# A change to a kernel

A Trainium2 kernel in raw Bass. Each change is traced through the code before it is run; then its result is given, and at the end why.

## The inputs

From the reference program:

~~~python
D_MODEL = 1024
BATCH = 1
SEQ = 256
DEPTH = 1
DEC_BATCH = 8
DEC_SEQ = 8
PAST_LEN = 2048
PAGE_SIZE = 128
N_META = 16
D_MIX = D_MODEL
C_A = D_MIX // 2
HEAD_A = 64
H_A = C_A // HEAD_A
C_B = D_MIX - C_A
CONV_W = 31
D_DECAY_LORA = 64
D_AAA_LORA = 64
D_GATE_LORA = 128
SHIFT_COLS = 3 * C_A + D_DECAY_LORA + D_AAA_LORA + D_GATE_LORA
IN_COLS = SHIFT_COLS + 2 * C_B
N_EXPERTS = 32
TOP_K = 4
D_FF = D_MODEL
SWIGLU_LIMIT = 7.0
SWIGLU_ALPHA = 1.702
MOE_BLOCK = 128
RMS_EPS = 1e-5
LN_EPS = 1e-5
GN_EPS = 64e-5
kernel_name = "rwkv7_conformer_conv_moe_hybrid_step"
~~~

The reference program's inputs, by name, type and shape:

~~~text
x_prompt: float32 [1, 256, 1024]
x_sample: float32 [8, 8, 1024]
state_wkv: float32 [1, 8, 8, 64, 64]
state_shift: float32 [1, 8, 1792]
state_conv: float32 [1, 8, 30, 512]
meta_tokens: float32 [16, 1024]
norm_mix: float32 [1, 1024]
w_in: float32 [1, 1024, 2816]
tshift_mu: float32 [1, 1792]
decay_w0: float32 [1, 512]
decay_w2: float32 [1, 64, 512]
iclr_a0: float32 [1, 512]
iclr_a2: float32 [1, 64, 512]
gate_g2: float32 [1, 128, 512]
k_k: float32 [1, 512]
k_a: float32 [1, 512]
r_k: float32 [1, 8, 64]
lnx_w: float32 [1, 512]
lnx_b: float32 [1, 512]
glu_b: float32 [1, 1024]
dw_weight: float32 [1, 31, 512]
dw_bias: float32 [1, 512]
conv_ln_w: float32 [1, 512]
conv_ln_b: float32 [1, 512]
w_out: float32 [1, 1024, 1024]
norm_ffn: float32 [1, 1024]
w_router: float32 [1, 1024, 32]
b_router: float32 [1, 32]
w_gate: float32 [1, 32, 1024, 1024]
b_gate: float32 [1, 32, 1024]
w_up: float32 [1, 32, 1024, 1024]
b_up: float32 [1, 32, 1024]
w_down: float32 [1, 32, 1024, 1024]
b_down: float32 [1, 32, 1024]
norm_final: float32 [1024]
~~~

## The kernel

This version passes the check below. Parts that the changes do not touch are left out, as marked.

~~~python
from contextlib import ExitStack
import concourse.bass as bass
from concourse import mybir
ALU = mybir.AluOpType
ACT = mybir.ActivationFunctionType
AX = mybir.AxisListType
F32 = mybir.dt.float32
BF16 = mybir.dt.bfloat16
I32 = mybir.dt.int32
U32 = mybir.dt.uint32
P = 128
DM = 1024
KC = DM // P
# ... lines 14 to 18 left out
TILES = [(0, 128), (128, 128), (256, NT - 256)]
# ... lines 20 to 35 left out
C = 64
# ... lines 37 to 44 left out
def build(nc, a):
    ctx = ExitStack()
    with ctx:
# ... lines 48 to 57 left out
        bank = ctx.enter_context(nc.psum_tensor("bank", [P, 8, 512], F32))
# ... lines 59 to 79 left out
        def b3(ap, n):
            return ap.unsqueeze(2).broadcast_to([ap.shape[0], ap.shape[1], n])
        def b2(ap, n):
            return ap.unsqueeze(1).broadcast_to([ap.shape[0], n, ap.shape[1]])
# ... lines 84 to 98 left out
        bias2 = take(2, DM, dt=BF16)
        cursor[0] = bias_at + 3 * CA
        expert_row = take(NE)
        gffn = take(KC)
# ... lines 103 to 131 left out
        def load_unit(sp, t):
# ... lines 133 to 138 left out
            else:
                u = OUT_ORDER[t - UNITS_IN]
                src = a["w_out"][0].rearrange("(c p) n -> p c n", p=P)[:, 2 * u:2 * u + 2, :]
                sp.dma_start(slot(t, DM), src).then_inc(unit_landed[slot_no(t)], 16)
# ... lines 143 to 153 left out
        xt = take(3, DM)
# ... lines 155 to 176 left out
        junk = [flat(v)[:, 0:DM] for v in (rT, kT, vT)]
# ... lines 178 to 206 left out
        a_index = {cb: i for i, cb in enumerate(cb for cb in order if cb < NBA)}
        at_block = {cb: n for n, cb in enumerate(order)}
# ... lines 209 to 217 left out
        def load_vectors(eng, first, last):
            for k in range(first, last):
# ... lines 220 to 225 left out
        with nc.Block() as block:
# ... lines 227 to 275 left out
            def _(act):
# ... lines 277 to 351 left out
                for t, (t0, n) in enumerate(TILES):
# ... lines 353 to 415 left out
            def _(pe):
                M = nc.tensor
                pe.wait_ge(R["consts_done"], 1)
                def idle_product(n):
                    for _ in range(n):
                        mm = M.matmul(bank[:, 6, 384:512], ones, ones, start=True, stop=True)
                    return mm
                idle_product(4)
                pe.wait_ge(R["g_in"], 16)
                M.transpose(bank[:, 7, 400:400 + KC], vrow[0:KC, 0, :], ident[0:KC, 0:KC]).then_inc(R["g_turned"], 1)
                idle_product(2)
                for i, (t0, n) in enumerate(TILES):
                    pe.wait_ge(x_in[i], 32 if i != 1 else 16)
                    for c in range(KC):
                        if i == 0 and c == KC - 1:
                            pe.wait_ge(R["g_copied"], 1)
                        mm = M.transpose(bank[:, c, t0:t0 + n], xt[0:n, i, P * c:P * c + P], ident[0:n, 0:n])
# ... lines 433 to 435 left out
                for i, (t0, n) in enumerate(TILES):
                    mm = M.matmul(bank[:, 7, t0:t0 + n], ones[0:n, :], rdiag[0:n, i, 0:n], start=True, stop=True)
                mm.then_inc(R["rbc_done"], 1)
                pe.wait_ge(R["xkeep_ready"], 2)
                idle_product(2).then_inc(R["idle_done"], 1)
# ... lines 441 to 479 left out
                for t, (t0, n) in enumerate(TILES):
                    M.matmul(bank[0:n, 4 + t, :], lor_tanh[:, t0:t0 + n], loraw[0:65, 0, :], start=True, stop=True)\
# ... lines 482 to 495 left out
                def cumulate(j):
                    for t, (t0, n) in enumerate(TILES):
                        w = 2 * (t // 2)
                        M.matmul(bank[:, 4 + 2 * (j % 2), t0:t0 + n], LDtok[0:n, t, P * j:P * j + P],
                                 cmask[0:n, w + 1, 0:n], start=True, stop=True)
                        mm = M.matmul(bank[:, 5 + 2 * (j % 2), t0:t0 + n], LDtok[0:n, t, P * j:P * j + P],
# ... lines 502 to 569 left out
            def _(dve):
# ... lines 571 to 582 left out
                for i, (t0, n) in enumerate(TILES):
# ... lines 584 to 591 left out
                V.tensor_scalar(small[:, 0:3], small[:, 8:11], 1.0 / DM, RMS_EPS, ALU.mult, ALU.add)\
# ... lines 593 to 595 left out
                V.tensor_tensor(rdiag, b2(ident, 3), b3(small[:, 12:15], P), ALU.mult).then_inc(R["rdiag_ready"], 1)
# ... lines 597 to 651 left out
                def conv_steps():
                    for k, (h, tap, r) in enumerate((h, tap, r) for h in range(2) for tap in range(CW) for r in range(2)):
# ... lines 654 to 810 left out
        S = {n: lsem("scan_" + n) for n in names}
        plan = [(l, p) for l in range(1, 6) for p in range(NP3) if l <= max(LAST[2 * p], LAST[2 * p + 1])]
        number = {x: k for k, x in enumerate(plan)}
        plan_t = [(l, p) for l, p in plan if l < max(LAST[2 * p], LAST[2 * p + 1])]
        number_t = {x: k for k, x in enumerate(plan_t)}
# ... lines 816 to 842 left out
        def scan_pool(pool):
# ... lines 844 to 857 left out
            s4 = seq4.unsqueeze(1).unsqueeze(3).broadcast_to([P, NPAIR, 4, HD])
            T.tensor_tensor(Kx, Ktok[2][:, 1].unsqueeze(2).broadcast_to([P, NPAIR, 4, HD]), s4, ALU.mult)
            T.tensor_tensor(Bx, Btok[2][:, 1].unsqueeze(2).broadcast_to([P, NPAIR, 4, HD]), s4, ALU.mult)\
                .then_inc(S["kx_ready"], 1)
            T.tensor_tensor(diagG, identc.unsqueeze(1).unsqueeze(1).broadcast_to([P, NPAIR, NSEQ, HD]),
                            eL[:, :, SM + SL - 1:NT:SL].unsqueeze(3).broadcast_to([P, NPAIR, NSEQ, HD]), ALU.mult)\
# ... lines 864 to 903 left out
        def scan_pe(pe):
            M = nc.tensor
            def turn(b, p, srcs):
                for q in range(2):
                    n = SZ[2 * p + q]
                    src, ts = srcs[q]
                    for j in range(NPAIR):
                        for i in range(2):
                            mm = M.matmul(bank2(b)[64 * i:64 * i + n, q, j, :], src[64 * i:64 * i + 64, j, ts:ts + n],
                                          ident[64 * i:64 * i + 64, 64 * i:64 * i + 64], start=True, stop=True)
                return mm
            M.transpose(bank[0:NBA * (1 + NSEQ), 7, 0:P], lastc[:, :], ident).then_inc(S["last_turned"], 1)
            for p in range(NP3):
                turn(3 + p, p, [(vT, CH[2 * p]), (vT, CH[2 * p + 1])]).then_inc(S["v_turned"], 1)
            for p in range(NP3):
# ... lines 919 to 923 left out
                turn(0, p, [(kT, CH[2 * p]), (Khat, 0) if p == 2 else (kT, CH[2 * p + 1])])\
                    .then_inc(S["kt_turned"], 1)
                turn(1, p, [(bT, CH[2 * p]), (Bhat, 0) if p == 2 else (bT, CH[2 * p + 1])])\
# ... lines 927 to 1026 left out
            def each(b, lhs, rhs, n_out, n_free, first, last):
                for j in range(NPAIR):
                    for i in range(2):
                        mm = M.matmul(bank1(b)[64 * i:64 * i + n_out, j, 0:n_free], lhs(i, j), rhs(i, j),
                                      start=(first and j == 0), stop=(last and j == NPAIR - 1))
# ... lines 1032 to 1114 left out
        def scan_dve(dve):
# ... lines 1116 to 1120 left out
            g_end = eL[:, :, SM + SL - 1:NT:SL].unsqueeze(3).broadcast_to([P, NPAIR, NSEQ, SL])
# ... lines 1122 to 1125 left out
            for p in range(NP3):
                for q in range(2):
                    w = int(2 * p + q == 5)
                    dve.wait_ge(S["sk_done"], 2 * p + q + 1)
                    V.tensor_tensor(MK[p][:, q], bankw(2 + q),
                                    msel[:, w].unsqueeze(1).broadcast_to([P, NPAIR, 2, C]), ALU.mult)\
# ... lines 1132 to 1162 left out
            for c in range(5):
# ... lines 1164 to 1170 left out
                g_end = eL[:, :, ts + n - 1:ts + n].broadcast_to([P, NPAIR, C])
# ... lines 1172 to 1178 left out
        h = at_word(0, 3, DM)
# ... lines 1180 to 1182 left out
        xT = at_word(3072, 4, 2, C)
# ... lines 1184 to 1187 left out
        xg = at_word(5504, 512)
# ... lines 1189 to 1195 left out
        fin = at_word(8000, 3, DM)
        acc = at_word(13440, 3, DM)
        xTk = at_word(13440, KC, NT)
        gfin = at_word(16512, DM)
# ... lines 1200 to 1204 left out
        lg4 = at_word(30336, NT)
        sq4 = at_word(30848, NT)
        ycg = at_word(31184, 4, NT)
        gT32 = at_word(31744, NT)
        Pm0 = at_word(32080, 3, C)
        Pg = at_word(32080, 3, 2, C)
        Pm = at_word(32528, 3, C)
        esel = at_word(32720, C, dt=BF16)
        rk = at_word(32752, 3)
        over = [7424]
        def bit(*shape, dt=F32):
            n = 1
            for d in shape:
                n *= d
            v = at_word(over[0], *shape, dt=dt)
            over[0] += (n + 1) // 2 if dt == BF16 else n
            assert over[0] <= 8000
            return v
        logits = bit(3, NE)
        best = bit(3, 8)
        left = bit(3, NE)
        top = bit(3, 8)
        ex = bit(3, NE)
        esum = bit(3)
        erec = bit(3)
        mask = bit(3, NE, dt=BF16)
        cnt, extra, incA, incB, exc = bit(NE), bit(NE), logits[:, 0, :], logits[:, 1, :], logits[:, 2, :]
        eps = small[:, 48:49]
        eps_fin = small[:, 49:50]
        F = {n: lsem("f_" + n) for n in [
            "x_in", "bias_raw", "wr_in", "gffn_in", "gfin_in", "bias_in",
            "ysum_done", "ysum_ready", "ymean_done", "y_centered", "y_squared", "yvar_done", "yroot_ready", "yinv_ready", "ybc_done",
# ... lines 1237 to 1243 stand in the diff
            "pgt_ready", "cmb_done", "cmb_read", "mstep", "pstep", "eps_set", "fin_sq", "fin_root", "fin_ready", "over_added"]}
        BIG = 2 * UNIT
        EU, NSLOT, GROUP = 6, 8, 4
        NGROUP = NE // GROUP
        PER = EU * GROUP
        landed = [lsem(f"big_landed{i}") for i in range(NSLOT)]
        last_landed = lsem("last_landed")
        extra_landed = lsem("extra_landed")
        second = [at_word(29824, 2, DM), at_word(0, 2, DM)]
        BIG_SLOT = [0, 1, 4, 5, 6, 2, 3, 7]
        FREED_BY = [0, 0, 0, 0, 0, UNITS_IN + 2, UNITS_IN + 4, UNITS_IN + 4]
        def counter(it, group=1, r=0):
            def at(m, c):
                return it * (group * m) + (r * m + c)
            return at
        def place(k, shift=1):
            return (k - shift) % NSLOT
        def unit_tile(s):
            s = BIG_SLOT[s]
            v = in_ring(BIG * s, BIG, 1)[:, :, 0] if s < 4 else at_word(EXT_AT[s - 4], BIG)
            return v.rearrange("p (c n) -> p c n", n=DM)
        def unit_src(e, n):
            w = a[("w_gate", "w_up", "w_down")[n // 2]][0][bass.ds(e, 1)]
            return w.rearrange("o (u p q) n -> u p (o q) n", u=2, q=4)[n % 2]
        def start_unit(sp, e, k, s):
            sp.dma_start(unit_tile(s), unit_src(e, k % EU)).then_inc(landed[s], 16)
        CMB_BANKS = [5, 4, 3, 2, 6, 7]
        ACC_BANKS = [[6, 7, 6], [0, 1, 2]]
        def out_rows(cc):
            t = UNITS_IN + OUT_ORDER.index(cc // 2)
            return slot(t, DM)[:, cc % 2, :]
        def project_z(pe, d, first=4, last=8):
            if d == 0 and first == 4:
# ... lines 1277 to 1281 left out
            for cc in range(first, last):
                mm = nc.tensor.matmul(bank[:, (d + 1) % 2, 0:NT], out_rows(cc)[:, P * d:P * d + P], zT[:, cc - 4, :],
                                      start=(cc == 4), stop=(cc == 7))
                if d == KC - 1 and cc == 5:
                    mm.then_inc(unit_used, 1)
            if last == 8:
                mm.then_inc(F["zp_done"], 1)
        def over_blocks(eng, body, after):
            n_over = eng.value_load(blocktab[0:1, NBLK:NBLK + 1], min_val=0, max_val=NOVER)
            with eng.If(n_over > 0):
                with eng.Fori(NE, NE + NOVER) as it:
                    with eng.If(n_over > it - NE):
                        body(it)
                after()
        fin_junk = at_word(8000 + 3 * DM, DM)
        with nc.Block() as block:
            @block.sync
            def _(sp):
                scan_sp(sp)
                sp.wait_ge(S["st_done"], 4)
                sp.wait_ge(S["e_ready"], len(plan))
                sp.dma_start(flat(xTk), xt_dram).then_inc(F["x_in"], 16)
                sp.wait_ge(S["w_done"], 5)
                sp.dma_start(wr, a["w_router"][0].rearrange("(c p) e -> p c e", c=KC)).then_inc(F["wr_in"], 16)
                sp.dma_start(brow, a["b_router"].broadcast_to([P, NE])).then_inc(F["wr_in"], 16)
                sp.dma_start(gffn2, a["norm_ffn"][0].rearrange("(c p) -> p c", c=KC),
                             allow_slow_non_contiguous=True).then_inc(F["wr_in"], 16)
                for u in range(2):
                    sp.dma_start(gffn.rearrange("p (q h) -> p h q", q=4)[:, u],
                                 a["norm_ffn"][0].rearrange("(u p q) -> u p q", u=2, q=4)[u],
                                 allow_slow_non_contiguous=True).then_inc(F["gffn_in"], 16)
                sp.wait_ge(F["zp_copied"], 1)
                sp.dma_start(a["wkv_prompt"][0, 0].rearrange("(j h) v k -> (h v) j k", h=2), zpT)\
                    .then_inc(out_stored, 16)
                for i, nm in enumerate(("b_gate", "b_up")):
# ... lines 1317 to 1324 stand in the diff
                for s in range(NSLOT):
                    k = s + 1 if s else 0
                    if s == 7:
                        sp.wait_ge(F["acc_turned"], 6)
                        for half in range(2):
                            sp.dma_start(second[half], unit_src(0, 1)[:, 2 * half:2 * half + 2, :])\
                                .then_inc(extra_landed, 16)
                    if s == 5:
                        sp.wait_ge(F["bias_split"], 1)
                        for b in range(3):
                            for q in range(4):
                                sp.dma_start(bias2[NE * b:NE * b + NE, :, 256 * q:256 * q + 256],
                                             bpart[b][NE * q:NE * q + NE, :, :]).then_inc(F["bias_in"], 16)
                    if FREED_BY[s]:
                        sp.wait_ge(unit_used, FREED_BY[s])
                    start_unit(sp, k // EU, k, s)
                sp.wait_ge(F["ssq_done"], 2)
                for q in range(4):
                    sp.dma_start(bdown[NE * q:NE * q + NE, :], a["b_down"][0][:, 512 * (q % 2):512 * (q % 2) + 512])\
                        .then_inc(F["bdown_in"], 16)
                for k in range(NSLOT + 1, PER):
                    sp.wait_ge(unit_used, UPRE + (k - NSLOT + 1 if k > NSLOT + 1 else 1))
                    start_unit(sp, k // EU, k, place(k))
                with sp.Fori(1, NGROUP - 1) as it:
                    for k in range(PER):
                        sp.wait_ge(unit_used, it * PER + (UPRE + k - NSLOT + 1))
                        start_unit(sp, it * GROUP + k // EU, k, place(k))
                for k in range(PER):
                    sp.wait_ge(unit_used, (NGROUP - 1) * PER + (UPRE + k - NSLOT + 1))
                    if k < PER - 1:
                        start_unit(sp, NE - GROUP + k // EU, k, place(k))
                    else:
                        for half, s in ((0, landed[place(k)]), (1, last_landed)):
# ... lines 1358 to 1363 stand in the diff
                    for n in range(EU):
                        start_unit(sp, e, n, n)
                sp.wait_ge(F["tab_ready"], 1)
                def again():
                    sp.wait_ge(F["fin_ready"], 6)
                over_blocks(sp, body, again)
                for i in range(3):
                    sp.wait_ge(F["fin_ready"], i + 1)
                    if i == 0:
                        sp.dma_start(a["y_prompt"][0, 0:P - META, :], fin[META:P, 0, :]).then_inc(out_stored, 16)
                    elif i == 1:
                        sp.dma_start(a["y_prompt"][0, P - META:2 * P - META, :], fin[:, 1, :])\
                            .then_inc(out_stored, 16)
                    else:
                        sp.dma_start(a["y_prompt"][0, 2 * P - META:SEQ, :], fin[0:META, 2, :])\
                            .then_inc(out_stored, 16)
                        sp.dma_start(a["y_sample"].rearrange("s t d -> (s t) d"), fin[META:META + NSA, 2, :])\
                            .then_inc(out_stored, 16)
                sp.wait_ge(out_stored, 16 * (stores[0] + 5 + 4))
            @block.gpsimd
            def _(pool):
                scan_pool(pool)
                T = nc.gpsimd
                pool.wait_ge(F["x_in"], 16)
                for d in range(KC):
                    pool.wait_ge(F["zp_ready"], d + 1)
                    T.tensor_tensor(x2T[:, d, :], x2T[:, d, :], xTk[:, d, :], ALU.add).then_inc(F["zx_ready"], 1)
                pool.wait_ge(F["yT_ready"], 4)
                pool.wait_ge(F["bias_raw"], 16 * 8)
                pstep = chain(pool, F["pstep"])
                pstep(T.tensor_copy(bpart[0], brq))
                pstep(T.tensor_tensor(brq, brq, bpart[0], ALU.subtract))
                pstep(T.tensor_copy(bpart[1], brq))
# ... lines 1397 to 1399 left out
            def _(act):
# ... lines 1401 to 1409 left out
                act.wait_ge(F["ysum_done"], 1)
                A.copy(yrstd, bank[:, 4, 0:NT]).then_inc(F["ysum_ready"], 1)
                take_z(1)
                for j in range(4):
                    act.wait_ge(F["y_centered"], j + 1)
                    A.activation(ysq[:, j, :], yT[:, j, :], ACT.Square).then_inc(F["y_squared"], 1)
                take_z(2)
                take_z(3)
                act.wait_ge(F["yvar_done"], 1)
                act.wait_ge(F["eps_set"], 1)
                A.activation(yrstd, bank[:, 2, 0:NT], ACT.Sqrt, bias=eps, scale=1.0 / HD)\
                    .then_inc(F["yroot_ready"], 1)
                for d in range(4, KC):
                    take_z(d)
                def take_acc(hb, i):
                    n = TILES[i][1]
                    act.wait_ge(F["acc_turned"], 3 * hb + i + 1)
                    A.copy(acc[0:n, i, 512 * hb:512 * hb + 512], bank[0:n, ACC_BANKS[hb][i], :])\
                        .then_inc(F["acc_ready"], 1)
                for d in range(KC):
                    act.wait_ge(F["x2_ready"], d + 1)
                    if d == 4:
                        act.wait_ge(F["ssq_done"], 1)
                    A.activation(xsq[:, d % 4, :], x2T[:, d, :], ACT.Square).then_inc(F["xsq_ready"], 1)
                    if d >= 5:
                        take_acc(0, d - 5)
                act.wait_ge(F["ssq_done"], 2)
                A.copy(sq4, bank[:, 5, 0:NT]).then_inc(F["sq4_ready"], 1)
                act.wait_ge(F["ms_ready"], 1)
                A.activation(small[:, 20:23], small[:, 16:19], ACT.Sqrt).then_inc(F["rms_ready"], 1)
                for i in range(3):
                    take_acc(1, i)
                def take_rows(n):
# ... lines 1443 to 1449 stand in the diff
                act.wait_ge(unit_used, UPRE + 2)
                for i, (t0, n) in enumerate(TILES):
                    A.activation(h[0:n, i, :], acc[0:n, i, :], ACT.Identity, scale=small[0:n, 28 + i:29 + i])\
                        .then_inc(F["h_ready"], 1)
                def sigmoid(at):
                    act.wait_ge(F["t1_ready"], at(1, 1))
                    A.activation(sg, t1, ACT.Sigmoid, scale=ALPHA).then_inc(F["sg_ready"], 1)
                def take_act(at):
                    act.wait_ge(F["a_turned"], at(1, 1))
                    A.copy(aT.rearrange("p m h s -> p (m h s)"), bank[:, 4, :]).then_inc(F["aT_ready"], 1)
                    act.wait_ge(F["pgt_done"], at(1, 1))
                    A.copy(PgT.rearrange("p i t -> p (i t)")[:, 0:NT], bank[:, 3, 0:NT]).then_inc(F["pgt_ready"], 1)
                def take_down(at):
                    act.wait_ge(unit_used, at(EU, UPRE + EU))
                    A.copy(ys, bank[:, 2, :]).then_inc(F["ys_ready"], 1)
# ... lines 1465 to 1471 stand in the diff
                        A.copy(gT32, bank[:, 6, 0:NT]).then_inc(F["gt_ready"], 1)
# ... lines 1473 to 1479 stand in the diff
                for r in range(GROUP):
                    body(counter(0, GROUP, r), first=(r == 0))
                with act.Fori(1, NGROUP - 1) as it:
                    for r in range(GROUP):
                        body(counter(it, GROUP, r))
                for r in range(GROUP):
                    body(counter(NGROUP - 1, GROUP, r), last=(r == GROUP - 1))
                act.wait_ge(F["eps_set"], 1)
                A.activation(small[:, 50:51], eps_fin, ACT.Sqrt)
                def norm(i):
                    n = TILES[i][1]
                    A.activation(fin_junk[0:n, :], acc[0:n, i, :], ACT.Square, accum_out=small[0:n, 40 + i:41 + i])\
                        .then_inc(F["fin_sq"], 1)
                def root(i, k):
                    n = TILES[i][1]
                    act.wait_ge(F["fin_sq"], k)
                    A.activation(small[0:n, 36 + i:37 + i], small[0:n, 40 + i:41 + i], ACT.Sqrt,
                                 bias=eps_fin[0:n, :], scale=1.0 / DM).then_inc(F["fin_root"], 1)
                for i in range(3):
                    act.wait_ge(F["cmb_read"], 6 * (NE - 1) + 2 * i + 2)
                    norm(i)
                    root(i, i + 1)
                act.wait_ge(F["tab_ready"], 1)
                def again():
                    act.wait_ge(F["over_added"], 1)
                    for i in range(3):
                        norm(i)
                        root(i, 4 + i)
                over_blocks(act, over_body, again)
            @block.tensor
            def _(pe):
                scan_pe(pe)
                M = nc.tensor
# ... lines 1513 to 1560 left out
                def turn_rows(hb):
                    for i, (t0, n) in enumerate(TILES):
                        if hb == 0 and i == 2:
                            pe.wait_ge(F["acc_ready"], 1)
                        for c in range(4):
                            mm = M.transpose(bank[0:n, ACC_BANKS[hb][i], c * P:c * P + P], x2T[:, 4 * hb + c, t0:t0 + n],
# ... lines 1567 to 1591 left out
                for i, (t0, n) in enumerate(TILES):
                    mm = M.matmul(bank[0:n, 6, NE * i:NE * i + NE], lg4[:, t0:t0 + n], expert_row,
# ... lines 1594 to 1596 left out
                for i, (t0, n) in enumerate(TILES):
                    mm = M.matmul(bank[0:n, 6, NE * 3 + i:NE * 3 + i + 1], sq4[:, t0:t0 + n], ones[:, 0:1],
                                  start=True, stop=True)
                mm.then_inc(F["ssum_done"], 1)
                turn_rows(1)
                def idle_product(n):
                    for hb in range(n):
                        M.matmul(bank[64 * (hb % 2):64 * (hb % 2) + 64, 4, :], ones[:, 0:C], acc[:, 0, 0:512],
                                 start=True, stop=True)
                pe.wait_ge(F["acc_ready"], 5)
                idle_product(2)
                pe.wait_ge(F["mask_ready"], 1)
                for i, (t0, n) in enumerate(TILES):
                    o = bank[:, 3, NE * i:NE * i + NE]
                    for k in range(i):
                        M.matmul(o, onesbf, mask[:, k, :], start=(k == 0), stop=False)
                    M.matmul(o, tribf[0:n, :], mask[0:n, i, :], start=(i == 0), stop=True)
                for i, (t0, n) in enumerate(TILES):
                    mm = M.matmul(bank[:, 3, NE * 3:NE * 4], onesbf[0:n, :], mask[0:n, i, :],
                                  start=(i == 0), stop=(i == 2))
                mm.then_inc(F["rank_done"], 1)
                idle_product(2)
                def gather(rows, sel):
                    for i, (t0, m) in enumerate(TILES):
                        for hb in range(2):
                            mm = M.matmul(bank[64 * hb:64 * hb + 64, 5, :], sel[0:m, i, :],
                                          rows[0:m, i, 512 * hb:512 * hb + 512], start=(i == 0), stop=(i == 2))
                    mm.then_inc(F["gat_done"], 1)
                def turn(src, b):
                    for m in range(4):
                        mm = M.transpose(bank[:, b, m * P:m * P + P], src.rearrange("t (p q) -> t q p", q=4)[:, m, :], ident)
                    return mm
                def product(at, k0, b, tokens, w3, over, final=False, first=False):
                    for u in range(2):
                        r, base, shift = over
                        k = EU * r + k0 + u
# ... lines 1633 to 1638 stand in the diff
                            pe.wait_ge(landed[0], 16)
                        else:
                            pe.wait_ge(landed[s], base + 16 * ((k - shift) // NSLOT + 1))
                        for c in range(4):
                            cc = 4 * u + c
                            w = second[c // 2][:, c % 2, :] if in_extra else unit_tile(s)[:, c, :]
                            if final and u == 1 and c == 2:
                                pe.wait_ge(last_landed, 16)
                            for hb in range(2):
                                mm = M.matmul(bank[64 * hb:64 * hb + 64, b, :], tokens(cc),
                                              w[:, 512 * hb:512 * hb + 512], start=(cc == 0),
                                              stop=(w3 == 2 and cc == KC - 1))
                        mm.then_inc(unit_used, 1)
                    if w3 == 0:
                        pe.wait_ge(F["esel_ready"], at(1, 1))
                    if w3 < 2:
                        for hb in range(2):
                            mm = M.matmul(bank[64 * hb:64 * hb + 64, b, :], esel[0:3 * NE, :],
                                          bias2[0:3 * NE, w3, 512 * hb:512 * hb + 512], start=False, stop=True)
                    return mm
                def next_rows(at):
                    pe.wait_ge(F["p_ready"], at(1, 1))
                    gather(h, Pm)
                def turn_act(at):
                    pe.wait_ge(F["act_ready"], at(1, 1))
                    turn(sw, 4).then_inc(F["a_turned"], 1)
                def turn_p(at):
                    pe.wait_ge(F["pg_ready"], at(1, 1))
                    for i, (t0, m) in enumerate(TILES):
# ... lines 1668 to 1674 stand in the diff
                def down(at, over, final=False):
                    pe.wait_ge(F["aT_ready"], at(1, 1))
                    product(at, 4, 2, lambda cc: aT[:, cc % 4, cc // 4, :], 2, over, final)
                def combine(at, biased=False):
                    pe.wait_ge(F["ys_ready"], at(1, 1))
                    pe.wait_ge(F["pgt_ready"], at(1, 1))
                    if biased:
                        pe.wait_ge(F["gt_ready"], 1)
                        pe.wait_ge(F["bdown_in"], 16 * 4)
                        for k, bk in enumerate(CMB_BANKS):
                            g, (t0, m) = k % 4, TILES[k // 2]
                            M.matmul(bank[0:m, bk, :], gT32[NE * g:NE * g + NE, t0:t0 + m], bdown[NE * g:NE * g + NE, :],
                                     start=True, stop=False)
                    for k, bk in enumerate(CMB_BANKS):
                        i, hb = k // 2, k % 2
                        t0, m = TILES[i]
                        M.matmul(bank[0:m, bk, :], PgT[64 * hb:64 * hb + 64, i, 0:m], ys[64 * hb:64 * hb + 64, :],
                                 start=not biased, stop=True).then_inc(F["cmb_done"], 1)
                def body(it, r, first=False, second=False, last=False):
                    at = counter(it, GROUP, r)
                    before = counter(it, GROUP, r - 1)
                    over = (r, it * (16 * PER // NSLOT), 1)
                    gate_up(at, over, first)
                    if not first:
                        if not second:
                            pe.wait_ge(F["cmb_read"], before(6, 0))
                        combine(before, biased=second)
                        pe.wait_ge(F["cmb_read"], before(6, 1))
                    if first:
                        pe.wait_ge(F["h_ready"], 3)
                    if not last:
                        next_rows(counter(it, GROUP, r + 1))
                    if not first:
                        pe.wait_ge(F["cmb_read"], before(6, 2))
                    turn_act(at)
                    if not first:
# ... lines 1711 to 1717 stand in the diff
                            g, i = k % 4, k // 2
                            t0, m = TILES[i]
                            mm = M.matmul(bank[NE * g:NE * g + NE, 6, t0:t0 + m], gates[0:m, i, :], ident[0:m, 0:m],
                                          start=True, stop=True)
                        mm.then_inc(F["gt_turned"], 1)
                    if not first:
                        pe.wait_ge(F["cmb_read"], before(6, 4))
                    down(at, over, final=last)
                def over_body(it):
                    at = counter(it)
# ... lines 1728 to 1734 stand in the diff
                    turn_p(at)
                    down(at, over)
# ... lines 1737 to 1747 stand in the diff
                with pe.Fori(1, NGROUP - 1) as it:
                    for r in range(GROUP):
                        body(it, r)
                for r in range(GROUP):
                    body(NGROUP - 1, r, last=(r == GROUP - 1))
                pe.wait_ge(F["cmb_read"], 6 * (NE - 1))
                combine(counter(NE - 1))
                pe.wait_ge(F["tab_ready"], 1)
                over_blocks(pe, over_body, lambda: None)
            @block.vector
            def _(dve):
                scan_dve(dve)
                V = nc.vector
                link = chain(dve, F["dstep"])
                dve.wait_ge(out_stored, 16 * stores[0])
                V.memset(eps, GN_EPS)
                V.memset(eps_fin, RMS_EPS).then_inc(F["eps_set"], 1)
                for j in range(4):
                    dve.wait_ge(F["ymean_done"], j + 1)
                    V.scalar_tensor_tensor(yT[:, j, :], bank[:, 4 + j, 0:NT], -1.0 / HD, yT[:, j, :],
                                           ALU.mult, ALU.add).then_inc(F["y_centered"], 1)
                for j in range(4):
                    dve.wait_ge(F["y_centered"], j + 1)
                    V.scalar_tensor_tensor(ycg[:, j, :], yT[:, j, :], vecA[:, V_LW + j:V_LW + j + 1], gT[:, j, :],
                                           ALU.mult, ALU.mult)
                for j in range(4):
                    last = V.scalar_tensor_tensor(bonT[:, j, :], bonT[:, j, :], vecA[:, V_LB + j:V_LB + j + 1],
                                                  gT[:, j, :], ALU.add, ALU.mult)
                link(last)
                dve.wait_ge(F["yroot_ready"], 1)
                V.reciprocal(yrstd, yrstd).then_inc(F["yinv_ready"], 1)
                dve.wait_ge(F["wr_in"], 48)
                V.tensor_tensor(wr, wr, b3(gffn2, NE), ALU.mult).then_inc(F["wrg_ready"], 1)
# ... lines 1781 to 1799 left out
                for i, n in ((0, P), (1, P), (2, TILES[2][1])):
                    last = V.tensor_scalar(small[0:n, 16 + i:17 + i], bank[0:n, 6, NE * 3 + i:NE * 3 + i + 1],
                                           1.0 / (32 * DM), RMS_EPS, ALU.mult, ALU.add)
                last.then_inc(F["ms_ready"], 1)
                dve.wait_ge(F["rms_ready"], 1)
                V.reciprocal(small[:, 28:31], small[:, 20:23]).then_inc(F["rstd_ready"], 1)
                dve.wait_ge(F["rstd_ready"], 1)
                dve.wait_ge(F["logits_done"], 1)
                for i in range(3):
                    last = V.scalar_tensor_tensor(logits[:, i, :], bank[:, 6, NE * i:NE * i + NE],
                                                  small[:, 28 + i:29 + i], brow, ALU.mult, ALU.add)
                link(last)
                for i in range(3):
                    last = V.max(out=best[:, i, :], in_=logits[:, i, :])
                link(last)
                link(V.tensor_copy(top[:, :, 0:TOPK], best[:, :, 0:TOPK]))
                for i in range(3):
                    last = V.match_replace(out=left[:, i, :], in_to_replace=top[:, i, :], in_values=logits[:, i, :],
                                           imm_value=-3.0e38)
                link(last)
                V.tensor_tensor(mask, left, logits, ALU.not_equal).then_inc(F["mask_ready"], 1)
                V.tensor_tensor(ex, logits, best[:, :, 0:1].broadcast_to([P, 3, NE]), ALU.subtract)\
                    .then_inc(F["top_ready"], 1)
                dve.wait_ge(F["rank_done"], 1)
                link(V.scalar_tensor_tensor(rankm, bank[:, 3, 0:3 * NE].rearrange("p (i e) -> p i e", e=NE), 1.0,
                                            mask, ALU.add, ALU.mult))
                for i, (t0, m) in enumerate(TILES):
                    last = V.tensor_scalar(Pm0[0:m, i, :], slot_iota[0:m, :], rankm[0:m, i, 0:1],
                                           small[0:m, 28 + i:29 + i], ALU.is_equal, ALU.mult)
                last.then_inc(F["p_ready"], 1)
                V.tensor_copy(cnt, bank[:, 3, NE * 3:NE * 4])
                V.memset(blockbase[:, 0:NE], 0.0)
                link(V.tensor_copy(blocktab[:, 0:NE], exp_iota))
                dve.wait_ge(F["gffn_in"], 32)
                dve.wait_ge(out_stored, 16 * (stores[0] + 5))
                def take_x(n):
                    dve.wait_ge(F["x_done"], n)
# ... lines 1837 to 1843 stand in the diff
                                                  scalar=0.0, op0=ALU.mult, op1=ALU.add,
                                                  accum_out=esum[:, i:i + 1])
                link(last)
                link(V.reciprocal(erec, esum))
                link(V.tensor_tensor(gates, ex, b3(erec, NE), ALU.mult))
                def make_p(col):
                    for i, (t0, m) in enumerate(TILES):
                        last = V.tensor_scalar(Pm[0:m, i, :], slot_iota[0:m, :], col(i, m), None, ALU.is_equal)
                    last.then_inc(F["p_ready"], 1)
                def make_pg(col, e):
                    for i, (t0, m) in enumerate(TILES):
                        last = V.tensor_scalar(Pg[0:m, i], b2(slot_iota[0:m, :], 2), col(i, m),
                                               gates[0:m, i, bass.ds(e, 1)], ALU.is_equal, ALU.mult)
                    last.then_inc(F["pg_ready"], 1)
                def make_esel(e):
                    V.tensor_scalar(esel[0:3 * NE, :], ones[0:3 * NE, 0:C], expert_row[0:3 * NE, bass.ds(e, 1)], None,
                                    ALU.mult).then_inc(F["esel_ready"], 1)
                def make_table():
                    link(V.tensor_scalar(extra, cnt, float(C), None, ALU.is_gt))
                    for b in range(2, -(-NT // C)):
                        link(V.scalar_tensor_tensor(extra, cnt, float(C * b), extra, ALU.is_gt, ALU.add))
                    link(V.tensor_copy(incA, extra))
                    src, dst = incA, incB
                    for d in (1, 2, 4, 8, 16):
                        V.tensor_copy(dst[:, 0:d], src[:, 0:d])
                        link(V.tensor_tensor(dst[:, d:NE], src[:, d:NE], src[:, 0:NE - d], ALU.add))
                        src, dst = dst, src
                    link(V.tensor_tensor(exc, src, extra, ALU.subtract))
                    pth = b3(exp_iota[:, 0:NOVER], NE)
                    found = sel3[:, 2 * NOVER:3 * NOVER, :]
                    link(V.tensor_tensor(found, b2(exc, NOVER), pth, ALU.is_le))
                    link(V.tensor_tensor(sel3[:, 0:NOVER, :], b2(src, NOVER), pth, ALU.is_gt))
                    link(V.tensor_tensor(found, found, sel3[:, 0:NOVER, :], ALU.mult))
# ... lines 1877 to 1899 left out
                def add_rows(at):
                    for i, (t0, m) in enumerate(TILES):
                        for hb in range(2):
                            k = 2 * i + hb
                            dve.wait_ge(F["cmb_done"], at(6, k + 1))
                            o = acc[0:m, i, 512 * hb:512 * hb + 512]
                            V.tensor_tensor(o, o, bank[0:m, CMB_BANKS[k], :], ALU.add).then_inc(F["cmb_read"], 1)
                def body(it, r, first=False, last=False):
# ... lines 1908 to 1911 left out
                    if first:
# ... lines 1913 to 1917 left out
                    if not first:
                        add_rows(counter(it, GROUP, r - 1))
                    if not last:
# ... lines 1921 to 1923 left out
                        take_x(at(1, 2))
                def over_body(it):
# ... lines 1926 to 1934 left out
                    take_x(at(1, 1))
                    glu(at, at(2, 2 - NE))
                    add_rows(at)
                body(0, 0, first=True)
# ... lines 1939 to 1946 left out
                dve.wait_ge(F["gfin_in"], 16)
                last_at = counter(NE - 1)
                def add_tile(i):
                    m = TILES[i][1]
                    for k in (2 * i, 2 * i + 1):
                        dve.wait_ge(F["cmb_done"], last_at(6, k + 1))
                        o = acc[0:m, i, 512 * (k % 2):512 * (k % 2) + 512]
                        V.tensor_tensor(o, o, bank[0:m, CMB_BANKS[k], :], ALU.add).then_inc(F["cmb_read"], 1)
                def scale(i, k):
                    n = TILES[i][1]
                    dve.wait_ge(F["fin_root"], k)
                    link(V.reciprocal(small[0:n, 44 + i:45 + i], small[0:n, 36 + i:37 + i]))
                    V.scalar_tensor_tensor(fin[0:n, i, :], acc[0:n, i, :], small[0:n, 44 + i:45 + i], gfin[0:n, :],
# ... lines 1960 to 1973 left out
_INS = ['x_prompt', 'x_sample', 'state_wkv', 'state_shift', 'state_conv', 'meta_tokens', 'norm_mix', 'w_in',
        'tshift_mu', 'decay_w0', 'decay_w2', 'iclr_a0', 'iclr_a2', 'gate_g2', 'k_k', 'k_a', 'r_k', 'lnx_w', 'lnx_b',
        'glu_b', 'dw_weight', 'dw_bias', 'conv_ln_w', 'conv_ln_b', 'w_out', 'norm_ffn', 'w_router', 'b_router',
        'w_gate', 'b_gate', 'w_up', 'b_up', 'w_down', 'b_down', 'norm_final']
_OUTS = [("y_prompt", (1, SEQ, DM)), ("y_sample", (NSEQ, SL, DM)), ("wkv_prompt", (1, 1, NH, HD, HD)),
# ... lines 1979 to 1995 left out
~~~

## The check

Each version is built for the chip and then run in the instruction-level simulator with its race detector on. The run must end, and the outputs must be finite and agree with the reference within bounds. A version can fail by a data race, a semaphore race, a deadlock, NaN or inf, wrong values, a read of memory that it has not written, or a refusal by the build. The simulator fills memory that was never written with NaN and refuses most reads of bytes that still belong to an earlier tile.

## Change 1, to the kernel above

~~~diff
--- before.py
+++ after.py
@@ -1237,7 +1237,7 @@
             "y_scaled", "yT_ready", "dstep",
             "zp_done", "zp_ready", "zx_ready", "xy_done", "x2_ready", "xsq_ready", "ssq_done", "lg_done", "lg4_ready", "sq4_ready",
             "acc_turned", "acc_ready", "ms_ready", "rms_ready", "wrg_ready", "ssum_done", "logits_done",
-            "rstd_ready", "h_ready", "gat_done", "xg_ready", "bdown_in", "gt_turned", "gt_ready",
+            "rstd_ready", "h_ready", "x0_done", "x0_ready", "gat_done", "xg_ready", "bdown_in", "gt_turned", "gt_ready",
             "zp_turned", "zp_copied", "top_ready", "ex_ready", "mask_ready", "rank_done", "tab_ready", "bias_split",
             "p_ready", "pg_ready", "esel_ready", "x_done", "x_ready", "g_done", "u_done",
             "t1_ready", "sg_ready", "act_ready", "a_turned", "aT_ready", "ys_ready", "pgt_done",
@@ -1317,8 +1317,6 @@
                     for q in range(4):
                         sp.dma_start(brq[NE * q:NE * q + NE, i, :], a[nm][0][:, 256 * q:256 * q + 256])\
                             .then_inc(F["bias_raw"], 16)
-                sp.dma_start(gfin, a["norm_final"].rearrange("(o d) -> o d", o=1).broadcast_to([P, DM]))\
-                    .then_inc(F["gfin_in"], 16)
                 sp.wait_ge(S["y_read"], 5)
                 sp.wait_ge(S["s_ready"], 5)
                 sp.wait_ge(S["zT_ready"], 4)
@@ -1358,6 +1356,8 @@
                             w = a["w_down"][0][NE - 1].rearrange("(u p q) n -> u p q n", u=2, q=4)[1]
                             sp.dma_start(unit_tile(place(k))[:, 2 * half:2 * half + 2, :], w[:, 2 * half:2 * half + 2, :])\
                                 .then_inc(s, 16)
+                sp.dma_start(gfin, a["norm_final"].rearrange("(o d) -> o d", o=1).broadcast_to([P, DM]))\
+                    .then_inc(F["gfin_in"], 16)
                 def body(it):
                     e = sp.value_load(blocktab[0:1, bass.ds(it, 1)], min_val=0, max_val=NE - 1)
                     sp.wait_ge(unit_used, it * EU + UPRE)
@@ -1443,7 +1443,6 @@
                     act.wait_ge(F["gat_done"], n)
                     A.copy(xg, bank[:, 5, :]).then_inc(F["xg_ready"], 1)
                 act.wait_ge(F["bias_split"], 1)
-                take_rows(1)
                 act.wait_ge(F["top_ready"], 1)
                 A.activation(ex, ex, ACT.Exp).then_inc(F["ex_ready"], 1)
                 act.wait_ge(out_stored, 16 * (stores[0] + 5))
@@ -1465,7 +1464,7 @@
                 def body(at, first=False, last=False):
                     sigmoid(at)
                     if not last:
-                        take_rows(at(1, 2))
+                        take_rows(at(1, 1))
                     take_act(at)
                     if first:
                         act.wait_ge(F["gt_turned"], 1)
@@ -1473,7 +1472,7 @@
                     take_down(at)
                 def over_body(it):
                     at = counter(it)
-                    take_rows(at(1, 1))
+                    take_rows(at(1, 0))
                     sigmoid(at)
                     take_act(at)
                     take_down(at)
@@ -1633,6 +1632,7 @@
                         s = place(k, shift)
                         in_extra = first and k == 1
                         if in_extra:
+                            pe.wait_ge(F["x_ready"], 1)
                             pe.wait_ge(extra_landed, 32)
                         elif first and k == 0:
                             s = 0
@@ -1668,7 +1668,7 @@
                         mm = M.transpose(bank[:, 3, i * P:i * P + m], Pg[0:m, i, :, :], ident[0:m, 0:m])
                     mm.then_inc(F["pgt_done"], 1)
                 def gate_up(at, over, first=False):
-                    pe.wait_ge(F["x_ready"], at(1, 1))
+                    pe.wait_ge(F["x0_ready"] if first else F["x_ready"], at(1, 1))
                     product(at, 0, 0, lambda cc: xT[:, cc % 4, cc // 4, :], 0, over, first=first)\
                         .then_inc(F["g_done"], 1)
                     product(at, 2, 1, lambda cc: xT[:, cc % 4, cc // 4, :], 1, over).then_inc(F["u_done"], 1)
@@ -1711,7 +1711,7 @@
                         pe.wait_ge(F["cmb_read"], before(6, 3))
                     turn_p(at)
                     if not last:
-                        pe.wait_ge(F["xg_ready"], at(1, 2))
+                        pe.wait_ge(F["xg_ready"], at(1, 1))
                         turn(xg, 5).then_inc(F["x_done"], 1)
                     if first:
                         for k in range(6):
@@ -1728,7 +1728,7 @@
                     over = (0, it * 16 + 16 * (PER * NGROUP // NSLOT - NE), 0)
                     pe.wait_ge(F["cmb_read"], at(6, 0))
                     next_rows(at)
-                    pe.wait_ge(F["xg_ready"], at(1, 1))
+                    pe.wait_ge(F["xg_ready"], at(1, 0))
                     turn(xg, 5).then_inc(F["x_done"], 1)
                     gate_up(at, over)
                     turn_act(at)
@@ -1737,11 +1737,13 @@
                     combine(at)
                 pe.wait_ge(F["p_ready"], 1)
                 pe.wait_ge(F["acc_ready"], 6)
-                gather(acc, Pm0)
-                idle_product(1)
-                pe.wait_ge(F["xg_ready"], 1)
-                turn(xg, 5).then_inc(F["x_done"], 1)
-                idle_product(2)
+                for u in range(2):
+                    for q in range(4):
+                        for i, (t0, m) in enumerate(TILES):
+                            mm = M.matmul(bank[:, 5, P * q + C * u:P * q + C * u + C],
+                                          acc[0:m, i, 512 * u:512 * u + 512].rearrange("t (p q) -> t q p", q=4)[:, q, :],
+                                          Pm0[0:m, i, :], start=(i == 0), stop=(i == 2))
+                    mm.then_inc(F["x_done"] if u else F["x0_done"], 1)
                 pe.wait_ge(F["bias_in"], 16 * 12)
                 for r in range(GROUP):
                     body(0, r, first=(r == 0), second=(r == 1))
@@ -1837,7 +1839,11 @@
                     V.tensor_tensor(xT, bank[:, 5, :].rearrange("p (m h s) -> p m h s", h=2, s=C),
                                     gffn.rearrange("p (m h) -> p m h", h=2).unsqueeze(3).broadcast_to([P, 4, 2, C]),
                                     ALU.mult).then_inc(F["x_ready"], 1)
-                take_x(1)
+                for u in range(2):
+                    dve.wait_ge(F["x_done"] if u else F["x0_done"], 1)
+                    V.tensor_tensor(xT[:, :, u, :], bank[:, 5, :].rearrange("p (m h s) -> p m h s", h=2, s=C)[:, :, u, :],
+                                    b3(gffn.rearrange("p (m h) -> p m h", h=2)[:, :, u], C), ALU.mult)\
+                        .then_inc(F["x_ready"] if u else F["x0_ready"], 1)
                 dve.wait_ge(F["ex_ready"], 1)
                 for i in range(3):
                     last = V.tensor_tensor_reduce(out=ex[:, i, :], in0=ex[:, i, :], in1=mask[:, i, :], scale=1.0,
~~~

### Trace

1. The hunks, in order.
- 1237: adds semaphores `x0_done` and `x0_ready`.
- 1317 and 1358: the `gfin` load (words 16512 to 17535, semaphore `gfin_in`) moves from before the expert weights to after the last weight unit on the sync queue.
- 1443: ACT loses `take_rows(1)`, that is one wait on `gat_done`, one write of `xg` and one `xg_ready`.
- 1465 and 1473: ACT's `take_rows` arguments drop by one.
- 1633: PE waits `x_ready` 1 before the second gate unit of the first expert.
- 1668: the first `gate_up` waits `x0_ready`.
- 1711 and 1728: PE's `xg_ready` waits drop by one.
- 1737: gather, idle products and turn become 24 direct matmuls from `acc` and `Pm0` into bank 5, with `x0_done` after 12 and `x_done` after 24.
- 1837: DVE's `take_x(1)` becomes two half reads of bank 5 into the halves of `xT`.

2. `gfin` move. `acc` starts at 13440 and holds 3*1024 words, so it ends at 16512, where `gfin` starts. `xTk` begins at 13440; with NT = 336 (`gT32` at 31744, the next region at 32080) it holds 2688 words and ends at 16128. The load now follows the wait `unit_used >= (NGROUP - 1) * PER + (UPRE + k - NSLOT + 1)` with k = 23. PE reaches that count inside the last expert without needing `gfin`. DVE's `dve.wait_ge(F["gfin_in"], 16)` precedes the tail that uses `gfin`, and one DMA still gives 16. No cycle arises, because PE's last products wait only on loads issued before this one.

3. `gat_done` and `xg_ready` counts. The removed initial gather gave `gat_done` 1. Now body r = 0 of group 0 runs `next_rows`, which gives `gat_done` 1; ACT waits `at(1, 1)` = 1, copies, and raises `xg_ready` to 1; PE waits `at(1, 1)` = 1. For expert 10 the gather gives 11 and `at(1, 1)` is 11 on both sides. Experts 0 to 30 gather, giving 31. The first overflow trip has it = 32: its gather gives 32, and `at(1, 0)` = 32. These close.

4. `x_done`, `x_ready` and `p_ready` counts. The new code raises `x_done` once (at u = 1) and `x_ready` once, as the old prologue did. Body 0's turn then makes `x_done` 2 and `take_x(at(1, 2))` waits 2; expert 1 waits `x_ready` 2. Overflow at it = 32: before it there are 1 + 31 = 32, its turn makes 33, and `take_x(at(1, 1))` waits 33. `p_ready` is 1 from `Pm0` and 2 for the first `next_rows`. These close.

5. Are the values the same? The old gather put rows at partition 64*hb + s, and `turn` sent column 4p + q of the half to partition p, bank column 128q + 64hb + s. The new stationary operand is `acc[0:m, i, 512*u + 4p + q]` over p, 128 columns with m rows; the moving operand is `Pm0[0:m, i, :]`, 64 columns. The output lands at partition p, columns `P * q + C * u` onward. For q = 3, u = 1 that is 448 to 511. The layout matches. The stationary operand is strided SBUF within a partition, with its partitions on dim 0. Stationary, moving and output shapes are [m, 128], [m, 64] and [128, 64].

6. Does a `start=True` in bank 5 damage an open group? Each (u, q) group runs i = 0, 1, 2 to its end before the next one starts. The Trainium skill's PSUM page says the first flag clears bits of the whole bank and not data, and that MATMULs complete in program order. Finished columns keep their sums. This closes.

7. First product. `gate_up` waits `x0_ready` 1, then u = 0 reads cc 0 to 3 as `xT[:, cc % 4, 0, :]`, the half DVE wrote first. u = 1 gives k = 1, so `in_extra` holds and PE waits `x_ready` 1 before reading `xT[:, :, 1, :]`. DVE's write of half 1 may overlap PE's read of half 0, but the bytes are disjoint runs of 64 words. The later up product follows the same wait. The next gather into bank 5 also follows it, so DVE has read both halves before that overwrite.

8. Waits lost with the removed block. The old `xg_ready` 1 wait also ordered PE after ACT's `bias_split`; PE still waits `bias_in` 16 * 12, whose loads on sync follow `bias_split`. PE keeps `acc_ready` 6, so banks 0, 1 and 2 are free before the products. ACT writes `h` only after `unit_used >= UPRE + 2`, after the `second` data at word 0 have been used. ACT's first `xg` write has no earlier reader left. This closes.

9. Bank 5 between the halves. PE issues for u = 0: 4 * 3 = 12 matmuls into columns 0-63, 128-191, 256-319 and 384-447, the last with `x0_done`. It goes straight to u = 1, 12 more matmuls into columns 64-127, 192-255, 320-383 and 448-511 of the same `bank[:, 5, ...]`. No wait stands between the two halves. DVE does `dve.wait_ge(F["x0_done"] if u else ...)` in effect with u = 0 taking `x0_done`, then reads `bank[:, 5, :]...[:, :, u, :]` on all 128 partitions. Can that read meet the u = 1 writes?

10. Following that question. DVE's read requires only `x0_done` 1; PE's u = 1 writes require nothing from DVE. The first thing ordering them is `x0_ready`, which PE waits only in `gate_up`, after all 24 matmuls. The bytes are disjoint, but the Trainium skill's PSUM page states that a TensorE write and a VectorE read in one bank and quadrant collide even at disjoint columns, with wrong data for the reader, and that guarding goes by bank and quadrant. Outputs on partitions 0 to 127 touch all four quadrants, and DVE reads all four. Before the change the single `x_done` came after the last write to bank 5, and the next write waited on `x_ready`, so this overlap could not occur.

11. Could timing hide it? DVE also waits `gffn_in` 32 and `out_stored` before the read. A late store could push the read behind PE's 12 matmuls, but nothing enforces that. With those already met, DVE starts as `x0_done` fires, while PE begins u = 1. The kernel itself guards such a case elsewhere: bank 7 columns 400 to 407 are read under `g_copied`, and PE waits for it before writing columns from `t0` = 0 of bank 7, which are disjoint bytes.

12. Remaining: DVE's operand shapes. `xT[:, :, u, :]` is [128, 4, 64], the bank view is the same, and `b3(gffn...[:, :, u], C)` is [128, 4, 64]. Only one input comes from PSUM. Legal.

13. Weighing. Counts, layout, SBUF reuse and the `gfin` move close. The one open place is bank 5: DVE's first half read is unordered with PE's second half writes in the same bank and quadrants. The forecast is a PSUM bank conflict there; doubt remains over whether the detector counts disjoint columns in one bank.

Verdict before the run: it fails with a data race (chance of passing: 27 in 100).

### Result

The version failed with a data race.

~~~text
PsumBankConflict: PSUM bank conflict (core 0): DVE READ(bank) and the earlier PE WRITE(bank) both use PSUM bank 5, partitions 0-31, and nothing orders them: the earlier instruction is PE instruction #1908 and engine DVE is only synchronized with PE instructions through #1898.
Prior Instruction I-3838 :  PE Matmult out=[dt.float32@bank_set+3008:[[4096, 128], [1, 64]]] in=[dt.float32@arena_set+35411:[[36800, 128], [1, 64]], dt.float32@arena_set+17286:[[36800, 128], [4, 128]]] start_tensor_calc=True stop_tensor_calc=False tile_size=(128, 128) tile_position=(0, 0) 
Current Instruction I-5403 : DVE TensorTensor wait:S[f_x0_done]>=1 out=[dt.float32@arena_set+6403:[[36800, 128], [128, 4], [1, 64]]] in=[dt.float32@bank_set+2560:[[4096, 128], [128, 4], [1, 64]], dt.float32@arena_set+2701:[[36800, 128], [2, 4], [0, 64]]] op=AluOpType.mult  update:S[f_x0_ready]++1
~~~

## Trying a fix

Step 10 found this fault: DVE's u = 0 read of bank 5 waits only for `x0_done`, through PE #1898. PE #1908, writing columns from 448, is the tenth u = 1 matmul. A separate bank for u = 1 removes the conflict and keeps the overlap.

~~~diff
--- before.py
+++ after.py
@@ -1741,5 +1741,5 @@
                     for q in range(4):
                         for i, (t0, m) in enumerate(TILES):
-                            mm = M.matmul(bank[:, 5, P * q + C * u:P * q + C * u + C],
+                            mm = M.matmul(bank[:, 2 if u else 5, P * q + C * u:P * q + C * u + C],
                                           acc[0:m, i, 512 * u:512 * u + 512].rearrange("t (p q) -> t q p", q=4)[:, q, :],
                                           Pm0[0:m, i, :], start=(i == 0), stop=(i == 2))
@@ -1842,5 +1842,6 @@
                 for u in range(2):
                     dve.wait_ge(F["x_done"] if u else F["x0_done"], 1)
-                    V.tensor_tensor(xT[:, :, u, :], bank[:, 5, :].rearrange("p (m h s) -> p m h s", h=2, s=C)[:, :, u, :],
+                    V.tensor_tensor(xT[:, :, u, :],
+                                    bank[:, 2 if u else 5, :].rearrange("p (m h s) -> p m h s", h=2, s=C)[:, :, u, :],
                                     b3(gffn.rearrange("p (m h) -> p m h", h=2)[:, :, u], C), ALU.mult)\
                         .then_inc(F["x_ready"] if u else F["x0_ready"], 1)
~~~

Bank 2 was last read by ACT's `take_acc(1, 2)`, which PE's wait for `acc_ready` 6 covers. Its next write is expert 0's down product, behind the `x_ready` wait. The `x0_ready` and `x_ready` waits also precede the next bank 5 gather. Counts and columns stay as they were. The remaining risk is a fault hidden behind the first, perhaps in the half reads of `xT` or in left-out lines, so a pass is likely. Chance of passing: 86 in 100.

The patched version passed the check.

The run confirms that giving u = 1 bank 2, on both the write and the read, removes the conflict in the simulator; the patched version was not run on a chip. It cures the fault, adds no wait, keeps the early read of half 0 beside the later matmuls, and gives up no part of the change. It does not prove the `gfin` move or the shifted counts one by one, since no run tested those hunks alone. A PE wait for `x0_ready` before the u = 1 matmuls would also order the two accesses, but it would give up the overlap; it was not run.

## Why change 1 failed

The deciding rule is on the Trainium skill's PSUM page: a TensorE write and a VectorE read in one bank and quadrant collide even at disjoint columns, raise an error and give the reader wrong data. In the kernel before the change, the single `x_done` followed the last write, and the next gather into bank 5 came after the `x_ready` wait. A chip would be harmed when the two accesses overlap in time (not run).

The trace in hindsight. The forecast before the first run was right. Steps 9 and 10 decided it.

Step 2 is false where it says PE reaches the count "inside the last expert": (NGROUP - 1) * PER + 23 - 8 + 1 = 168 + 16 = 184 units past `UPRE`. Experts 0 to 29 use 180, so that is the fourth unit of expert 30, and the last expert is 31. The absence of a cycle still holds.

The doubt in step 13, whether the detector counts disjoint columns of one bank, is settled: it does. The pass of the patched version agrees with the trace closing the counts, the layout and the `gfin` move in the simulator.

To carry over. When a change signals a reader after part of a PSUM bank is written, check whether TensorE goes on writing that bank and quadrant without waiting for the reader; disjoint columns do not separate the two. A different bank, a different quadrant of the same bank, or a wait between the two accesses does.
